# A change to a kernel

A Trainium2 kernel in raw Bass. Each change is traced through the code before it is run; then its result is given, and at the end why.

## The inputs

From the reference program:

~~~python
D_MODEL = 2048
BATCH = 1
SEQ = 512
DEPTH = 1
CHUNK = 64
WINDOW = 128
WIN_CHUNKS = WINDOW // CHUNK
HEAD_DIM = 64
ATTN_WIDTH = D_MODEL // 2
N_Q_HEADS = ATTN_WIDTH // HEAD_DIM
N_KV_HEADS = 2
Q_PER_KV = N_Q_HEADS // N_KV_HEADS
KV_WIDTH = N_KV_HEADS * HEAD_DIM
POOL_WIDTH = D_MODEL - ATTN_WIDTH
POOL_WINDOWS = (2, 4, 8, 16)
N_POOL_GROUPS = len(POOL_WINDOWS)
POOL_GROUP = POOL_WIDTH // N_POOL_GROUPS
MIX_WIDTH = ATTN_WIDTH + POOL_WIDTH
MIX_IN = ATTN_WIDTH + 2 * KV_WIDTH + POOL_WIDTH
N_MEM = 256
X_HEADS = 4
X_HEAD_DIM = 128
X_WIDTH = X_HEADS * X_HEAD_DIM
N_GROUPS = 4
EXPERTS_PER_GROUP = 8
N_EXPERTS = N_GROUPS * EXPERTS_PER_GROUP
TOP_K = 2
D_FF_EXPERT = D_MODEL // 4
MOE_BLOCK = 128
EPS = 1e-6
NEG_INF = -1e30
kernel_name = "hybrid_swa_pool_memxattn_hmoe"
_drawn_inputs = setup_inputs
def setup_inputs(seed: int = 0) -> dict:
    key = jax.random.key(seed)
    ks = jax.random.split(key, 25)
    f32 = jnp.float32
    nrm = lambda k, shape, scale: jax.random.normal(k, shape, f32) * scale
    gain = lambda k, shape: 1.0 + 0.02 * jax.random.normal(k, shape, f32)
    L = DEPTH
    return {
        "x": nrm(ks[0], (BATCH, SEQ, D_MODEL), 1.0),
        "mem": nrm(ks[1], (BATCH, N_MEM, D_MODEL), 1.0),
        "mix_norm_g": gain(ks[2], (L, D_MODEL)),
        "w_in": nrm(ks[3], (L, D_MODEL, MIX_IN), D_MODEL ** -0.5),
        "q_norm_g": gain(ks[4], (L, HEAD_DIM)),
        "k_norm_g": gain(ks[5], (L, HEAD_DIM)),
        "sink_logits": nrm(ks[6], (L, N_Q_HEADS), 0.5),
        "pool_w": nrm(ks[7], (L, N_POOL_GROUPS, POOL_GROUP, POOL_GROUP), POOL_GROUP ** -0.5),
        "pool_scale": gain(ks[8], (L, POOL_WIDTH)),
        "w_out": nrm(ks[9], (L, MIX_WIDTH, D_MODEL), MIX_WIDTH ** -0.5),
        "xattn_norm_g": gain(ks[10], (L, D_MODEL)),
        "mem_norm_g": gain(ks[11], (L, D_MODEL)),
        "xq_w": nrm(ks[12], (L, D_MODEL, X_WIDTH), D_MODEL ** -0.5),
        "xkv_w": nrm(ks[13], (L, D_MODEL, 2 * X_WIDTH), D_MODEL ** -0.5),
        "xq_norm_g": gain(ks[14], (L, X_HEAD_DIM)),
        "xk_norm_g": gain(ks[15], (L, X_HEAD_DIM)),
        "xo_w": nrm(ks[16], (L, X_WIDTH, D_MODEL), X_WIDTH ** -0.5),
        "ffn_norm_g": gain(ks[17], (L, D_MODEL)),
        "router_group_w": nrm(ks[18], (L, D_MODEL, N_GROUPS), D_MODEL ** -0.5),
        "router_group_b": nrm(ks[19], (L, N_GROUPS), 0.01),
        "router_expert_w": nrm(ks[20], (L, N_GROUPS, D_MODEL, EXPERTS_PER_GROUP), D_MODEL ** -0.5),
        "router_expert_b": nrm(ks[21], (L, N_GROUPS, EXPERTS_PER_GROUP), 0.01),
        "expert_w_gate": nrm(ks[22], (L, N_EXPERTS, D_MODEL, D_FF_EXPERT), D_MODEL ** -0.5),
        "expert_w_up": nrm(ks[23], (L, N_EXPERTS, D_MODEL, D_FF_EXPERT), D_MODEL ** -0.5),
        "expert_w_down": nrm(ks[24], (L, N_EXPERTS, D_FF_EXPERT, D_MODEL), D_FF_EXPERT ** -0.5),
    }
def setup_inputs(seed=0):
    import zlib
    import numpy as np
    out = dict(_drawn_inputs(seed))
    spreads = {}
    factors = {'mix_norm_g': 2.712,
     'q_norm_g': 6.319,
     'k_norm_g': 8.0,
     'sink_logits': 3.421,
     'xattn_norm_g': 8.0,
     'mem_norm_g': 5.878,
     'xq_norm_g': 5.533,
     'xk_norm_g': 8.0,
     'router_group_b': 32.384,
     'router_expert_b': 47.192,
     'ffn_norm_g': 8.0}
    for name, (base, spread) in spreads.items():
        noise = np.random.default_rng([zlib.crc32(name.encode()), seed]).standard_normal(out[name].shape)
        drawn = base * np.exp(spread * noise) if base else spread * noise
        out[name] = jnp.asarray(drawn.astype(out[name].dtype))
    for name, factor in factors.items():
        out[name] = (out[name] * factor).astype(out[name].dtype)
    return out
~~~

## The kernel

This version passes the check below. Parts that the changes do not touch are left out, as marked.

~~~python
from contextlib import ExitStack
import concourse.bass as bass
from concourse import mybir
P = 128
F32 = mybir.dt.float32
I32 = mybir.dt.int32
F32R = mybir.dt.float32r
ALU = mybir.AluOpType
ACT = mybir.ActivationFunctionType
AX = mybir.AxisListType.X
ds = bass.ds
D = 2048
S = 512
NT = S // P
KD = D // P
HD = 64
# ... lines 17 to 24 left out
XD = 128
POOLT = 8
NG, EPG = 4, 8
NE = NG * EPG
FF = 512
KF = FF // P
EPS = 1e-6
NEG = -1e30
SLOTS = 64
MORE = -(-S // SLOTS) - 1
NOVER = 2 * ((2 * S // (SLOTS + 1) + 1) // 2)
NBLK = NE + NOVER
TCOL = NBLK + 2
ABSENT = 1024
ROUND = 1.5 * 2.0 ** 29
CHK = 2048
# ... lines 41 to 47 stand in the diff
NCOL = NG + NE
def hybrid_block(nc, x, mem, mix_norm_g, w_in, q_norm_g, k_norm_g, sink_logits, pool_w, pool_scale,
                 w_out, xattn_norm_g, mem_norm_g, xq_w, xkv_w, xq_norm_g, xk_norm_g, xo_w, ffn_norm_g,
                 router_group_w, router_group_b, router_expert_w, router_expert_b,
                 expert_w_gate, expert_w_up, expert_w_down, out):
    hn_dram = nc.dram_tensor("normed_rows", (S, D), F32, kind="Internal").ap()
    with ExitStack() as ctx:
        def sb(name, shape, dt=F32):
            return ctx.enter_context(nc.sbuf_tensor(name, shape, dt))
        def sem(name):
            return ctx.enter_context(nc.semaphore(name))
        with ExitStack() as shared:
            shared.enter_context(nc.sbuf_tensor("slots_0_1", [P, 2 * CHK], F32))
            in_hi = shared.enter_context(nc.sbuf_tensor("w_in_high", [P, 2, KD // 2, P], F32R))
            in_lo = shared.enter_context(nc.sbuf_tensor("w_in_low", [P, 2, KD // 2, P], F32R))
            att_lo = shared.enter_context(nc.sbuf_tensor("attention_low", [P, KD // 2, S], F32R))
# ... lines 64 to 66 left out
        with nc.sbuf_tensor("normed_low", [P, NT, KD, P], F32R) as h_lo:
            pass
        X = sb("residual", [P, NT, D])
        with nc.sbuf_tensor("mix_high", [P, KD, S], F32R) as mix_hi:
            pass
        with ExitStack() as shared:
            shared.enter_context(nc.sbuf_tensor("below_last_y_low", [P, 6144], F32))
            last_lo = shared.enter_context(nc.sbuf_tensor("last_y_low", [P, 4, 512], F32R))
        H = sb("transposed_acts", [P, KD, S])
        with ExitStack() as shared:
            shared.enter_context(nc.sbuf_tensor("below_y", [P, D], F32))
            last_hi = shared.enter_context(nc.sbuf_tensor("last_y_high", [P, 4, 512], F32R))
            y_hi = shared.enter_context(nc.sbuf_tensor("y_high", [P, 4, 512], F32R))
            spread = shared.enter_context(nc.sbuf_tensor("spread", [P, S], F32R))
            shared.enter_context(nc.sbuf_tensor("ramp_of_tokens", [P, S], F32))
            last_spread = shared.enter_context(nc.sbuf_tensor("last_spread", [P, S], F32R))
        with nc.sbuf_tensor("pool_low", [P, KD // 2, S], F32R) as pool_lo:
            pass
        PB = sb("proj_buffer", [P, NCT * S])
        with ExitStack() as shared:
# ... lines 87 to 90 left out
            shared.enter_context(nc.sbuf_tensor("below_block_tokens", [P, 96], F32))
            Bv_r = shared.enter_context(nc.sbuf_tensor("block_tokens", [P, 2 * NT, TCOL], F32R))
        with nc.sbuf_tensor("y_low", [P, 4, 512], F32R) as y_lo:
# ... lines 94 to 109 left out
        cols = sb("slot_columns", [P, 1], I32)
# ... lines 111 to 113 left out
        ps = ctx.enter_context(nc.psum_tensor("ps", [P, 8, 512], F32))
        def slot(s):
            return ring[:, s * CHK:(s + 1) * CHK]
        hs = PB[:, 0:2 * D].rearrange("p (b d) -> p b d", b=2)
# ... lines 118 to 120 left out
        wr = PB[:, 8192:8192 + KD * NCOL].rearrange("p (k c) -> p k c", c=NCOL)
        tri = PB[:, 8768:8896]
        tokf = PB[:, 8960:8960 + TCOL]
        gate = PB[:, 9024:9024 + TCOL]
# ... lines 125 to 130 left out
        vB = PB[:, 4096:5120].rearrange("p (e t c) -> p e t c", e=2, t=NT)
        spare = PB[:, 4096:6144].rearrange("p (t n) -> p t n", n=512)
        Hf = H[:, :, :].rearrange("p k s -> p (k s)")
        PTX = slot(7)[:, 0:1024]
        qn = slot(7)[:, 1024:1536].rearrange("p (h n) -> p h n", n=XD)
        junk = slot(7)[:, 1536:2048]
# ... lines 137 to 142 stand in the diff
        memx = scr[:, 0:4096].rearrange("p (t d) -> p t d", t=2)
        memT = scr[:, 4096:8192].rearrange("p (k m) -> p k m", m=NM)
        sqm = scr[:, 8192:9216]
        rtm = scr[:, 9216:10240]
        bias = scr[:, 0:3072].rearrange("p (h n) -> p h n", n=WIN)
        Ssb = scr[:, 3072:4608].rearrange("p (h n) -> p h n", n=WIN)
# ... lines 149 to 161 left out
        G_MIX, G_XAT, G_MEM, G_FFN = 0, KD, 2 * KD, 3 * KD
        G_POOL = 4 * KD
        G_Q, G_K, G_XQ, G_XK = (G_POOL + POOLT + j for j in range(4))
        landed = [sem(f"landed{s}") for s in range(NSLOT)]
        used = sem("chunks_used")
# ... lines 167 to 268 left out
        xsT_ready = sem("xsT_ready")
        gu_copied = sem("gu_copied")
        gu_turned = sem("gu_turned")
        sil_ready = sem("sil_ready")
        act_ready = sem("act_ready")
        y_act = sem("y_act")
# ... lines 275 to 280 stand in the diff
        stored = sem("stored")
        act_link = sem("act_link")
        dve_link = sem("dve_link")
        pool_link = sem("pool_link")
        xkv_v = xkv_w[0].rearrange("(k p) n -> p k n", p=P)
        w_in_v = w_in[0].rearrange("(k p) n -> p k n", p=P)
# ... lines 287 to 291 left out
        OUT_ORDER = (2, 3, 0, 1)
        for half in range(2):
            for c in range(4):
                early.append((9 + len(early) % 3, xkv_v[:, 4 * c:4 * c + 4, half * XW:(half + 1) * XW], XW))
# ... lines 296 to 299 left out
        for n, ct in enumerate([8] + list(range(8)) + list(range(9, NCT))):
# ... lines 301 to 311 left out
        SEQ_XO = len(early)
        for c in range(4):
            early.append((8 + c, xo_v[:, c:c + 1, :], D))
        UE = SEQ_XO - 1
# ... lines 316 to 318 left out
        early_loads = [sum(1 for e in early if e[0] == s) for s in range(NSLOT)]
# ... lines 320 to 324 left out
        def chunk_landed(eng, n):
            eng.wait_ge(landed[early[n][0]], 16 * (loads_before[n] + 1))
# ... lines 327 to 341 left out
        carve([("m1", (NT, NG + 1)), ("m2", (NT, NG + 1)), ("cand", (NT * (NG + 1), EPG)), ("ti", (NT, NG + 1)),
# ... lines 343 to 346 left out
               ("inside", (NT, NE)), ("beyond", (NT, NE)), ("place", (NT, NE)), ("sel", (2, NT, NE)), ("at", (2, NT)),
# ... lines 348 to 352 left out
        block = ctx.enter_context(nc.Block())
        gate_v = expert_w_gate[0].rearrange("e (p c k) n -> e p c (k n)", c=2, k=8)
        up_v = expert_w_up[0].rearrange("e (p c k) n -> e p c (k n)", c=2, k=8)
        down_v = expert_w_down[0].rearrange("e (p c f) n -> e p c (f n)", c=2, f=2)
        def expert_unit(e, u):
# ... lines 358 to 363 stand in the diff
            return (4, 0, 2, 6, 8, 10)[u]
        def unit(u):
            return ring[:, unit_slot(u) * CHK:(unit_slot(u) + 2) * CHK]
        @block.sync
        def _(sp):
            for t in range(2):
                sp.dma_start(memx[:, t, :], mem[0, t * P:(t + 1) * P, :]).then_inc(mem_in[t], 16)
            for n, (s, src, width) in enumerate(early):
                if n in (2, 3):
                    for t in range(2 * n - 4, 2 * n - 2):
                        sp.dma_start(X[:, t, :], x[0, t * P:(t + 1) * P, :]).then_inc(x_in[t], 16)
                if n == SEQ_OUT + 1:
                    sp.wait_ge(halves_used, HALVES_IN)
                if n == SEQ_OUT + 3:
                    for t in range(NT):
                        sp.dma_start(X[:, t, :], x[0, t * P:(t + 1) * P, :]).then_inc(x_again, 16)
                if n == SEQ_XO:
                    sp.wait_ge(halves_used, HALVES_IN + 32)
                last = [m for m in range(n) if early[m][0] == s]
                if last:
                    sp.wait_ge(used, last[-1] + 1)
                sp.dma_start(slot(s).rearrange("p (k n) -> p k n", n=width), src).then_inc(landed[s], 16)
            for u in range(6):
                if u == 1:
                    sp.wait_ge(used, SEQ_XQ + 2)
                if u == 2:
                    sp.wait_ge(xq_done, NT)
                if u == 3:
                    sp.wait_ge(o_done, 28)
                    sp.wait_ge(parts_done, 32)
                sp.dma_start(unit(u), expert_unit(0, u)).then_inc(landed[unit_slot(u)], 16)
            def load_extra(j):
                at = j % 2 * CHK
                for buf in extra[j]:
                    n = buf.shape[1]
                    sp.dma_start(buf, expert_unit(EXTRA, j // 2)[:, at:at + n]).then_inc(extra_in, 16)
                    at += n
            sp.wait_ge(hn_stored[1], 32)
            sp.wait_ge(h_turned, 56)
            load_extra(0)
            sp.wait_ge(logits_done, 1)
            load_extra(1)
            load_extra(2)
            sp.wait_ge(table_ready, 1)
            load_extra(3)
            def load_units(e, b, which):
                for u in which:
                    sp.wait_ge(used, b * 6 + (UE - 6 + u + 1))
                    sp.dma_start(unit(u), expert_unit(e, u)).then_inc(landed[unit_slot(u)], 16)
            def load_expert(e, b):
                load_units(e, b, range(6))
            for half in range(2):
                for u in range(2):
                    if half == 0:
                        sp.wait_ge(first_used, u + 1)
                    else:
                        sp.wait_ge(used, UE + u + 1)
                    sp.dma_start(unit(u)[:, half * CHK:(half + 1) * CHK], expert_unit(1, u)[:, half * CHK:(half + 1) * CHK]
                                 ).then_inc(landed[unit_slot(u)], 16)
            load_units(1, 1, range(2, 6))
            for b in range(2, EXTRA):
                load_units(b, b, range(6))
# ... lines 426 to 438 stand in the diff
                sp.dma_start(out[0, t * P:(t + 1) * P, side * 1024:(side + 1) * 1024],
                             X[:, t, side * 1024:(side + 1) * 1024]).then_inc(stored, 16)
            sp.wait_ge(stored, 16 * 2 * NT)
        @block.gpsimd
        def _(pool):
# ... lines 444 to 455 left out
            link(g.tensor_scalar(io64[:, :], io[:, :], float(SLOTS), None, ALU.mult))
# ... lines 457 to 463 left out
            for i in range(4 * NT):
                t, b = i // 4, i % 4
                pool.wait_ge(h_hi_ready, i + 1)
                g.tensor_tensor(h_lo[:, t, 4 * b:4 * b + 4, :], whole[:, i % 2, :].rearrange("p (k n) -> p k n", n=P),
                                mix_hi[:, 4 * b:4 * b + 4, t * P:(t + 1) * P].bitcast(F32),
                                ALU.subtract).then_inc(h_lo_ready, 1)
            pool.wait_ge(kx_ready, 2)
            pool.wait_ge(used, 8)
# ... lines 472 to 497 left out
            for h in range(NH):
# ... lines 499 to 502 left out
                g.tensor_scalar(part, part, -slope, None, ALU.mult).then_inc(bias_reset, 1)
            pool.wait_ge(ramp_ready, 1)
            for i in range(8):
# ... lines 506 to 518 left out
                g.tensor_tensor(u, wsum[:, c, 16:528], u, ALU.subtract).then_inc(d_ready, 1)
                pool.wait_ge(d_ready, i + 1)
            pool.wait_ge(used, SEQ_POOL + 1)
# ... lines 522 to 524 left out
            for grp in range(NG):
                pool.dma_start(wr[:, :, grp * EPG:(grp + 1) * EPG],
                               router_expert_w[0, grp].rearrange("(p k) e -> p k e", k=KD)).then_inc(router_in, 16)
            pool.dma_start(wr[:, :, NE:NCOL], router_group_w[0].rearrange("(p k) e -> p k e", k=KD)).then_inc(router_in, 16)
# ... lines 529 to 539 left out
            def gather(pair):
# ... lines 541 to 545 left out
                else:
                    wait_past(pool, xs_turned, turned_)
                    g.tensor_copy(cols[:, 0:1], tokf[:, ds(column, 1)]).then_inc(idx_copied, 1)
# ... lines 549 to 561 left out
            more = pool.value_load(meta[0:1, NOVER:NOVER + 1], min_val=0, max_val=NOVER)
# ... lines 563 to 567 left out
        def _(act):
# ... lines 569 to 589 left out
            def root_of(T):
                act.wait_ge(ssq_done, T + 1)
                a.activation(stat[:, 1, T:T + 1], stat[:, 0, T:T + 1], ACT.Sqrt, bias=eps[:, 0:1],
                             scale=1.0 / D).then_inc(root_done, 1)
# ... lines 594 to 625 left out
            for b in range(2):
                act.wait_ge(xk_ss, b + 1)
                a.activation(rtm[:, b * 512:(b + 1) * 512], ps[:, b, :], ACT.Sqrt, bias=eps[:, 0:1],
                             scale=1.0 / XD).then_inc(xk_root, 1)
# ... lines 630 to 645 left out
            def root(n):
# ... lines 647 to 649 left out
                a.activation(rt[:, n % 2, :], ps[:, (n - 1) % 4, :], ACT.Sqrt, bias=eps[:, 0:1],
                             scale=1.0 / HD).then_inc(q_root, 1)
# ... lines 652 to 701 left out
            def pool_high(m):
                if m < 7:
                    act.wait_ge(pool_done, m + 1)
                else:
                    act.wait_ge(used, SEQ_POOL + 1)
                a.activation(mix_hi[:, 8 + m, :], ps[:, POOL_BANKS[m % 3], :], ACT.Copy,
                             scale=gT[:, G_POOL + m:G_POOL + m + 1]).then_inc(pool_hi_ready, 1)
            def attention_high(i):
# ... lines 710 to 712 left out
                a.activation(mix_hi[:, part[0], part[1]], a_raw[:, part[0], part[1]], ACT.Copy).then_inc(att_hi_ready, 1)
            def weights_high(u):
# ... lines 715 to 719 left out
                a.activation(w_hi[:, (u + 2) % 4], chunk(n, 512)[:, 2 * (u % 2):2 * (u % 2) + 2, :],
                             ACT.Copy).then_inc(w_hi_ready, 1)
# ... lines 722 to 748 left out
            def query_squares(t):
# ... lines 750 to 756 left out
                a.activation(qstat[:, 1, t, :], qstat[:, 0, t, :], ACT.Sqrt, bias=eps[:, 0:1],
                             scale=1.0 / XD).then_inc(xq_root, 1)
# ... lines 759 to 766 left out
            def probs_out(t):
                act.wait_ge(xp_turned, 2 * t + 1)
                a.activation(PTX[:, 0:512], ps[:, 6, :], ACT.Copy).then_inc(xpt_act, 1)
# ... lines 770 to 775 left out
            def scaled_rows(t):
# ... lines 777 to 782 left out
                for m in range(4):
                    k = 4 * ((m + 2) % 4)
                    a.activation(hs[:, t % 2, :].rearrange("q (k p) -> q k p", p=P)[:, k:k + 4, :],
                                 X[:, t, :].rearrange("q (p k) -> q k p", k=KD)[:, k:k + 4, :], ACT.Copy,
                                 scale=stat[:, 2, 10 + t:11 + t]).then_inc(rows_ready, 1)
# ... lines 788 to 810 left out
            a.activation(tri_r[:, :], tri, ACT.Copy).then_inc(rounded_ready, 1)
            a.activation(ones_r[:, :], ones[:, :], ACT.Copy).then_inc(rounded_ready, 1)
            a.activation(M_r[:, NT, :], io[:, 0:NE], ACT.Copy, scale=0.0).then_inc(rounded_ready, 1)
            cross_squares(3)
            root_of(13)
            scaled_rows(3)
            a.activation(sm[:, 4, 0:1], eps[:, 0:1], ACT.Exp)
            act.wait_ge(gmax_done, 1)
# ... lines 819 to 837 stand in the diff
            with act.Fori(1, NE // 2 - 1) as it:
                b = it * 2
                block_act(b, 0)
                block_act(b + 1, 1)
            more = act.value_load(meta[0:1, NOVER:NOVER + 1], min_val=0, max_val=NOVER)
            with act.If(more > 0):
                with act.Fori(NE // 2 - 1, NBLK // 2) as it:
                    b = it * 2
# ... lines 846 to 853 stand in the diff
            links = [0]
            def link(ins):
                links[0] += 1
                ins.then_inc(dve_link, 1)
                dve.wait_ge(dve_link, links[0])
            def wide(ap, *shape):
                return ap.broadcast_to(list(shape))
            def scale_front(T, rows):
# ... lines 862 to 864 left out
                v.tensor_scalar(rows, rows, stat[:, 2, T:T + 1], None, ALU.mult).then_inc(front_scaled, 1)
# ... lines 866 to 868 left out
            def turned(T, dstT, at, gcol):
                for b in range(4):
                    dve.wait_ge(h_turned, T * 4 + b + 1)
                    v.tensor_tensor(dstT[:, 4 * b:4 * b + 4, at:at + P],
                                    ps[:, b, :].rearrange("p (k n) -> p k n", n=P),
                                    wide(gT[:, gcol + 4 * b:gcol + 4 * b + 4].unsqueeze(2), P, 4, P),
                                    ALU.mult).then_inc(hT_ready, 1)
# ... lines 876 to 880 left out
            for t in range(2):
                for b in range(4):
                    dve.wait_ge(h_turned, t * 4 + b + 1)
                    v.tensor_tensor(memT[:, 4 * b:4 * b + 4, t * P:(t + 1) * P],
                                    ps[:, 4 * t + b, :].rearrange("p (k n) -> p k n", n=P),
                                    wide(gT[:, G_MEM + 4 * b:G_MEM + 4 * b + 4].unsqueeze(2), P, 4, P),
                                    ALU.mult).then_inc(hT_ready, 1)
            def rows_turned(t):
                for b in range(4):
# ... lines 890 to 893 left out
                    v.tensor_tensor(whole[:, i % 2, :].rearrange("p (k n) -> p k n", n=P),
                                    ps[:, b, :].rearrange("p (k n) -> p k n", n=P),
                                    wide(gT[:, G_MIX + 4 * b:G_MIX + 4 * b + 4].unsqueeze(2), P, 4, P),
                                    ALU.mult).then_inc(hT_ready, 1)
# ... lines 898 to 904 left out
            for b in range(2):
                dve.wait_ge(xk_root, b + 1)
                link(v.reciprocal(rtm[:, b * 512:(b + 1) * 512], rtm[:, b * 512:(b + 1) * 512]))
                v.scalar_tensor_tensor(out=kx[:, 2 * b:2 * b + 2, :].rearrange("p h n -> p (h n)"),
                                       in0=ps[:, 4 + b, :], scalar=gT[:, G_XK:G_XK + 1],
                                       in1=rtm[:, b * 512:(b + 1) * 512],
                                       op0=ALU.mult, op1=ALU.mult).then_inc(kx_ready, 1)
            rows_turned(3)
            def cut_tile(v_, s, half):
# ... lines 914 to 917 left out
                v.tensor_tensor(in_lo[:, half], raw, in_hi[:, half].bitcast(F32), ALU.subtract).then_inc(w_lo_ready, 1)
# ... lines 919 to 929 left out
            def normed_keys():
# ... lines 931 to 933 left out
                for g in range(2):
                    half = slice(g * HD, (g + 1) * HD)
# ... lines 936 to 945 left out
            def normed_queries(n):
                dve.wait_ge(q_root, n + 1)
                link(v.reciprocal(rt[:, n % 2, :], rt[:, n % 2, :]))
                v.scalar_tensor_tensor(out=proj[:, n - 1, :], in0=ps[:, 4 + (n - 1) % 4, :], scalar=gT[:, G_Q:G_Q + 1],
                                       in1=rt[:, n % 2, :], op0=ALU.mult, op1=ALU.mult).then_inc(q_ready, 1)
# ... lines 951 to 963 left out
            def softmax_top(i):
# ... lines 965 to 970 left out
                for n, j in enumerate(SCORE_BANKS):
                    dve.wait_ge(scores_done, 4 * i + n + 1)
                    v.scalar_tensor_tensor(out=Ssb[:, 2 * j:2 * j + 2, :],
                                           in0=ps[:, j, 0:2 * WIN].rearrange("p (h n) -> p h n", n=WIN),
                                           scalar=HD ** -0.5, in1=bias[:, 8 * g + 2 * j:8 * g + 2 * j + 2, :],
                                           op0=ALU.mult, op1=ALU.add).then_inc(scores_read, 1)
# ... lines 977 to 1198 left out
            v.tensor_tensor(M_r[:, 0:NT, :].rearrange("p t (g e) -> p t g e", e=EPG), of_groups("both"), gh_e,
                            ALU.mult).then_inc(picks, 1)
# ... lines 1201 to 1203 left out
            v.tensor_tensor(r["gs"], L[:, :, NE:NCOL], wide(r["m1"][:, :, NG].unsqueeze(2), P, NT, NG),
                            ALU.subtract).then_inc(gmax_done, 1)
# ... lines 1206 to 1219 left out
            link(v.tensor_tensor(r["place"], r["beyond"], r["inside"], ALU.add))
# ... lines 1221 to 1230 left out
            v.tensor_tensor(Bv_r[:, :, :].rearrange("p (k t) c -> p k t c", k=2), r["one"].rearrange("p (k t) c -> p k t c", k=2),
                            wide(tok[:, :].unsqueeze(1).unsqueeze(3), P, 2, NT, TCOL), ALU.mult).then_inc(block_onehot, 1)
# ... lines 1233 to 1238 left out
            v.tensor_scalar(cols[0:SLOTS, :], ps[0:SLOTS, 4, 0:1], float(ABSENT), None, ALU.add).then_inc(first_ids, 1)
            v.tensor_scalar(cols[SLOTS:P, :], ps[0:SLOTS, 4, 1:2], float(ABSENT), None, ALU.add).then_inc(first_ids, 1)
# ... lines 1241 to 1243 left out
            link(v.tensor_tensor(r["w"][:, 0], r["gg"], r["w"][:, 1], ALU.mult))
            link(v.tensor_tensor(r["w"][:, 1], r["w"][:, 0], r["et"], ALU.mult))
            v.tensor_tensor(r["Bw"], r["one"], wide(r["w"].rearrange("p k t -> p (k t)").unsqueeze(2), P, 2 * NT, TCOL),
                            ALU.mult).then_inc(gates_onehot, 1)
# ... lines 1248 to 1251 left out
            link(v.tensor_scalar(r["ev"][:, NOVER:NOVER + 1], r["upto"][:, NE - 1:NE], 1.0 / SLOTS, None, ALU.mult))
            link(v.tensor_copy(meta, r["ev"][0:1, :]))
            dve.wait_ge(gates_done, 1)
            link(v.tensor_copy(gate[0:SLOTS, :], ps[0:SLOTS, 5, 0:TCOL]))
            v.tensor_copy(gate[SLOTS:P, :], ps[0:SLOTS, 5, 0:TCOL]).then_inc(table_ready, 1)
            def turn_evac(pair):
                for q in range(4):
                    dve.wait_ge(xs_turned, pair * 4 + (q + 1))
                    v.tensor_tensor(xsT[:, 4 * q:4 * q + 4, :],
                                    ps[:, TURN_BANKS[q], :].rearrange("p (k n) -> p k n", n=P),
                                    wide(gF[:, 4 * q:4 * q + 4].unsqueeze(2), P, 4, P),
                                    ALU.mult).then_inc(xsT_ready, 1)
            def add_part_of(i, bank, done, signal):
                t, side = part_of(i)
                dve.wait_ge(part_done, done)
                part = X[:, t, side * 1024:(side + 1) * 1024]
                v.tensor_tensor(part, ps[:, bank:bank + 2, :].rearrange("p b n -> p (b n)"), part,
                                ALU.add).then_inc(signal, 1)
# ... lines 1270 to 1278 stand in the diff
                dve.wait_ge(y_act, b * 2 + (side + 1))
                v.scalar_tensor_tensor(out=low[par * SLOTS:(par + 1) * SLOTS, 2 * side:2 * side + 2, :], in0=ps[rows, 4:6, :],
                                       scalar=gate[rows, ds(b, 1)],
                                       in1=high[par * SLOTS:(par + 1) * SLOTS, 2 * side:2 * side + 2, :].bitcast(F32),
                                       op0=ALU.mult, op1=ALU.subtract).then_inc(y_dve, 1)
            def block_dve(b, par, pair):
                if par == 0 and pair is not None:
                    add_parts(pair * 8 - 8, 0)
                gated(b)
                if par == 0 and pair is not None:
                    add_parts(pair * 8 - 8, 1)
                if par == 1:
                    turn_evac(1 if pair is None else pair + 1)
                    v.tensor_scalar(spread[:, :], tramp, tokf[:, ds(b - 1, 1)], None, ALU.is_equal).then_inc(spread_ready, 1)
                for side in range(2):
                    y_rest(b, par, side, y_hi, y_lo)
# ... lines 1295 to 1308 stand in the diff
            block_dve(0, 0, None)
            block_dve(1, 1, None)
            with dve.Fori(1, NE // 2 - 1) as it:
                b = it * 2
                block_dve(b, 0, it)
                block_dve(b + 1, 1, it)
            more = dve.value_load(meta[0:1, NOVER:NOVER + 1], min_val=0, max_val=NOVER)
            with dve.If(more > 0):
                with dve.Fori(NE // 2 - 1, NBLK // 2) as it:
# ... lines 1318 to 1320 left out
                for half in range(2):
                    add_parts(4 * NBLK - 8, half, last=True)
            with dve.If(more < 1):
                last_blocks()
        @block.tensor
        def _(pe):
            mm, turn = nc.tensor.matmul, nc.tensor.transpose
# ... lines 1328 to 1330 left out
            def turn_tile(T, rows, first):
# ... lines 1332 to 1338 left out
            def memory_keys(c):
                chunk_landed(pe, c)
                w = chunk(c, XW)
                for kk in range(4):
                    k = 4 * c + kk
                    for f in range(XH):
                        ins = mm(ps[:, 4 + f // 2, (f % 2) * NM:(f % 2 + 1) * NM], w[:, kk, f * P:(f + 1) * P],
                                 memT[:, k, :], start=(k == 0 and f % 2 == 0), stop=(k == KD - 1),
                                 skip_group_check=True)
                ins.then_inc(used, 1)
            def memory_values(c):
# ... lines 1350 to 1356 left out
                ins.then_inc(used, 1)
# ... lines 1358 to 1371 left out
            for b in range(2):
                mm(ps[:, b, :], ones[:, :], sqm[:, b * 512:(b + 1) * 512], start=True, stop=True).then_inc(xk_ss, 1)
# ... lines 1374 to 1380 left out
            def col_tile(n, bank, between=None):
                for half in range(2):
                    pe.wait_ge(w_hi_ready, n * 2 + (half + 1))
                    pe.wait_ge(w_lo_ready, n * 2 + (half + 1))
                    for kk in range(KD // 2):
                        k = half * (KD // 2) + kk
                        high_k = mix_hi[:, k, :].rearrange("p (t n) -> p t n", n=P)
                        for part, (w_, h_) in enumerate(((in_hi, high_k), (in_hi, h_lo[:, :, k, :]), (in_lo, high_k))):
                            ins = mm(ps[:, bank, :].rearrange("p (t n) -> p t n", n=P), w_[:, half, kk, :], h_, start=(k == 0 and part == 0),
                                     stop=(k == KD - 1 and part == 2))
                            if half == 1 and kk == 0 and part == 0:
                                ins.then_inc(used, 1)
# ... lines 1393 to 1395 left out
            def head_sums(n, bank, b):
                pe.wait_ge(q_sq, n + 1)
                mm(ps[:, bank, :], blk[:, :], sq[:, b, :], start=True, stop=True).then_inc(q_ss, 1)
# ... lines 1399 to 1413 left out
            def scores(i):
                t, g = i // 2, i % 2
                for m in (0, 4, 1, 5, 2, 6, 3, 7):
                    hp = slice(m // 4 * HD, (m // 4 + 1) * HD)
                    for at, n, col in WINDOW[m % 2]:
                        ins = mm(ps[:, m // 2, (m % 2) * WIN + at:(m % 2) * WIN + at + n],
                                 proj[hp, 4 * g + m % 4, t * P:(t + 1) * P],
                                 kdup[hp, g, t * P + col:t * P + col + n], start=True, stop=True,
                                 skip_group_check=True)
# ... lines 1423 to 1486 left out
            def out_products(n, t, u):
                c, half = OUT_ORDER[u // 2 % 4], u % 2
# ... lines 1489 to 1578 left out
            def xvalues(t):
# ... lines 1580 to 1585 left out
                for h in range(XH):
                    for m in range(2):
                        ins = mm(ps[:, 3, h * P:(h + 1) * P], vx[:, m, h * P:(h + 1) * P],
                                 PTX[:, (2 * h + m) * P:(2 * h + m + 1) * P], start=(m == 0), stop=(m == 1),
                                 skip_group_check=True)
# ... lines 1591 to 1669 left out
            mm(ps[:, 5, 0:(NT + 1) * NE], tri_r[:, :], M_r[:, :, :].rearrange("p t e -> p (t e)"), start=True, stop=False,
               skip_group_check=True)
            for t in range(NT):
                later = NT - t
                ins = mm(ps[:, 5, (t + 1) * NE:(NT + 1) * NE].rearrange("p (t e) -> p t e", e=NE), ones_r[:, :],
                         M_r[:, t, :].unsqueeze(1).broadcast_to([P, later, NE]), start=False, stop=(t == NT - 1),
                         skip_group_check=True)
# ... lines 1677 to 1689 left out
            def turn_rows(pair):
                rows = pair * 16 + 16
                if not isinstance(pair, int):
                    rows = pe.to_reg(rows)
                pe.wait_ge(gathered, rows)
# ... lines 1695 to 1699 left out
            def expert_landed(b, u):
                s = unit_slot(u)
                if isinstance(b, int) and b == EXTRA and u < 2:
                    pe.wait_ge(extra_in, 16 * 5)
                else:
                    loads = 1
                    if u < 2 and not (isinstance(b, int) and b < 1):
                        loads += 1
                    if u < 2 and not (isinstance(b, int) and b < EXTRA):
                        loads -= 1
                    pe.wait_ge(landed[s], b * 16 + 16 * (early_loads[s] + loads))
            def gate_up_weights(b, u, kk):
                if isinstance(b, int) and b == EXTRA and u < 2:
                    parts = extra[2 * u + kk // 4]
                    each = 4 // len(parts)
                    return parts[kk % 4 // each].rearrange("p (k n) -> p k n", n=FF)[:, kk % each, :]
                return unit(u).rearrange("p (k n) -> p k n", n=FF)[:, kk, :]
            def spread_matmuls(i, bank, onehot, high, low, start=True, stop=True):
                t, side = part_of(i)
                for y in (high, low):
                    for n in range(2):
                        ins = mm(ps[:, bank + n, :], onehot[:, t * P:(t + 1) * P], y[:, 2 * side + n, :],
                                 start=(start and y is high), stop=(stop and y is low))
                return ins
            def spread_parts(before, half, last=False):
                for i in range(4 * half, 4 * half + 4):
                    if i >= 2:
                        if last:
                            pe.wait_ge(sum_ready, i - 1)
                        else:
                            pe.wait_ge(part_added, before + (i - 1))
                    spread_matmuls(i, (6, 2)[i % 2], spread, y_hi, y_lo).then_inc(part_done, 1)
            def last_pair(blocks):
                pe.wait_ge(y_dve, 2 * blocks)
# ... lines 1734 to 1752 stand in the diff
                                ins.then_inc(used, 1)
            def turn_gu(b):
                pe.wait_ge(gu_copied, b + 1)
# ... lines 1756 to 1768 stand in the diff
                        ins = mm(ps[half, 4 + n % 2, :], act_t[:, f * SLOTS:(f + 1) * SLOTS],
                                 w[:, n * 512:(n + 1) * 512], start=(f == 0), stop=(f == KF - 1), skip_group_check=True)
                    if f % 2 == 1:
                        ins.then_inc(used, 1)
            def block_pe(b, par, pair):
                gate_up(b, par)
                if par == 1:
                    if pair is not None:
                        pe.wait_ge(part_added, pair * 8)
                    turn_rows(1 if pair is None else pair + 1)
                behind = par == 0 and pair is not None
                if behind:
                    pe.wait_ge(y_dve, b * 2)
                    pe.wait_ge(spread_ready, pair)
                    spread_parts(pair * 8 - 8, 0)
                turn_gu(b)
                if behind:
                    spread_parts(pair * 8 - 8, 1)
# ... lines 1787 to 1818 stand in the diff
            block_pe(1, 1, None)
            block_pe(2, 0, 1)
            block_pe(3, 1, 1)
            with pe.Fori(2, NE // 2 - 1) as it:
                b = it * 2
                block_pe(b, 0, it)
                block_pe(b + 1, 1, it)
            more = pe.value_load(meta[0:1, NOVER:NOVER + 1], min_val=0, max_val=NOVER)
            with pe.If(more > 0):
                with pe.Fori(NE // 2 - 1, NBLK // 2) as it:
# ... lines 1829 to 1832 left out
            with pe.If(more < 1):
                last_blocks()
_INS = ['x', 'mem', 'mix_norm_g', 'w_in', 'q_norm_g', 'k_norm_g', 'sink_logits', 'pool_w', 'pool_scale', 'w_out',
        'xattn_norm_g', 'mem_norm_g', 'xq_w', 'xkv_w', 'xq_norm_g', 'xk_norm_g', 'xo_w', 'ffn_norm_g',
        'router_group_w', 'router_group_b', 'router_expert_w', 'router_expert_b', 'expert_w_gate',
        'expert_w_up', 'expert_w_down']
_OUTS = [((1, S, D), 'float32')]
# ... lines 1840 to 1857 left out
~~~

## The check

Each version is built for the chip and then run in the instruction-level simulator with its race detector on. The run must end, and the outputs must be finite and agree with the reference within bounds. A version can fail by a data race, a semaphore race, a deadlock, NaN or inf, wrong values, a read of memory that it has not written, or a refusal by the build. The simulator fills memory that was never written with NaN and refuses most reads of bytes that still belong to an earlier tile.

## Change 1, to the kernel above

~~~diff
--- before.py
+++ after.py
@@ -41,7 +41,7 @@
 TURN_BANKS = (2, 3, 6, 7)
 POOL_BANKS = (4, 6, 7)
 SCORE_BANKS = (0, 2, 1, 3)
-LAST_BANKS = (6, 2, 0)
+LAST_BANKS = (6, 2, 4)
 NSLOT = 12
 EXTRA = 3
 NA = 4
@@ -137,6 +137,7 @@
         xsT = Hf[:, 0:KD * P].rearrange("p (k n) -> p k n", n=P)
         extra = [[PB[:, 2048:4096]], [Hf[:, 4096:6144]], [Hf[:, 6144:8192]], [Hf[:, 3072:4096], PB[:, 7168:8192]]]
         act_t = Hf[:, 2048:2048 + KF * SLOTS]
+        last_act_t = Hf[:, 3072:3072 + KF * SLOTS]
         sil = Hf[:, 2304:2304 + KF * SLOTS]
         gu = Hf[:, 2560:2560 + FF]
         scr = ring[:, NA * CHK:NSLOT * CHK]
@@ -275,6 +276,8 @@
         y_dve = sem("y_dve")
         tramp_ready = sem("token_ramp_ready")
         spread_ready = sem("spread_ready")
+        last_rows_in = sem("last_rows_in")
+        last_down = sem("last_down_half_done")
         part_done = sem("part_done")
         part_added = sem("part_added")
         sum_ready = sem("sum_ready")
@@ -358,6 +361,9 @@
             if u < 4:
                 return (gate_v, up_v)[u % 2][ds(e, 1), :, u // 2, :].rearrange("e p m -> p (e m)")
             return down_v[ds(e, 1), :, u - 4, :].rearrange("e p m -> p (e m)")
+        LAST_UNITS = [(e, u) for e in (NE - 2, NE - 1) for u in range(4)]
+        LAST_UNITS += [(e, u) for e in (NE - 2, NE - 1) for u in (4, 5)]
+        last_down_v = expert_w_down[0, NE - 1].rearrange("(p f) n -> p f n", f=KF)
         def part_of(i):
             return i % NT, i // NT
         def unit_slot(u):
@@ -426,13 +432,28 @@
             load_units(EXTRA + 1, EXTRA, range(2))
             load_units(EXTRA, EXTRA, range(2, 6))
             load_units(EXTRA + 1, EXTRA + 1, range(2, 6))
-            with sp.Fori(EXTRA + 2, NE) as b:
+            with sp.Fori(EXTRA + 2, NE - 2) as b:
                 load_expert(b, b)
             more = sp.value_load(meta[0:1, NOVER:NOVER + 1], min_val=0, max_val=NOVER)
             with sp.If(more > 0):
+                with sp.Fori(NE - 2, NE) as b:
+                    load_expert(b, b)
                 with sp.Fori(0, NOVER) as j:
                     e = sp.value_load(meta[0:1, ds(j, 1)], min_val=0, max_val=NE - 1)
                     load_expert(e, j + NE)
+            with sp.If(more < 1):
+                for k, (e, u) in enumerate(LAST_UNITS):
+                    s = unit_slot(k % 6)
+                    sp.wait_ge(used, (NE - 2) * 6 + (UE - 6 + k + 1))
+                    if e < NE - 1 or u < 4:
+                        sp.dma_start(unit(k % 6), expert_unit(e, u)).then_inc(landed[s], 16)
+                        continue
+                    cols = unit(k % 6).rearrange("p (f n) -> p f n", n=1024)
+                    rows = KF if u == 4 else 2
+                    sp.dma_start(cols[:, 0:rows, :], last_down_v[:, 0:rows, (u - 4) * 1024:(u - 3) * 1024]
+                                 ).then_inc(landed[s], 16)
+                    if u == 5:
+                        sp.dma_start(cols[:, 2:KF, :], last_down_v[:, 2:KF, 1024:D]).then_inc(last_rows_in, 16)
             for i in range(2 * NT):
                 t, side = part_of(i)
                 sp.wait_ge(sum_ready, i + 1)
@@ -819,19 +840,23 @@
             a.activation(rq["eg"], rq["gs"], ACT.Exp).then_inc(gexp_done, 1)
             act.wait_ge(top_done, 1)
             a.activation(rq["et"], rq["dt"], ACT.Exp).then_inc(texp_done, 1)
-            def block_act(b, par, high=y_hi):
-                act.wait_ge(used, b * 6 + (UE + 4))
+            def gate_act(b, units=4):
+                act.wait_ge(used, b * 6 + (UE + units))
                 a.activation(gu.rearrange("q (f p) -> q f p", p=P), ps[:, 0, :].rearrange("q (p f) -> q f p", f=KF),
                              ACT.Copy).then_inc(gu_copied, 1)
                 act.wait_ge(gu_turned, b + 1)
                 wait_past(act, act_ready, b)
                 a.activation(sil.rearrange("p (f n) -> p f n", n=SLOTS), guT[:, :, 0:SLOTS],
                              ACT.Silu).then_inc(sil_ready, 1)
-                act.wait_ge(used, b * 6 + (UE + 6))
+            def down_act(b, par, high=y_hi, units=6):
+                act.wait_ge(used, b * 6 + (UE + units))
                 for side in range(2):
                     rows = slice(side * SLOTS, (side + 1) * SLOTS)
                     a.activation(high[par * SLOTS:(par + 1) * SLOTS, 2 * side:2 * side + 2, :], ps[rows, 4:6, :], ACT.Copy,
                                  scale=gate[rows, ds(b, 1)]).then_inc(y_act, 1)
+            def block_act(b, par):
+                gate_act(b)
+                down_act(b, par)
             act.wait_ge(table_ready, 1)
             block_act(0, 0)
             block_act(1, 1)
@@ -846,8 +871,15 @@
                     block_act(b, 0)
                     block_act(b + 1, 1)
             with act.If(more < 1):
-                block_act(NE - 2, 0, last_hi)
-                block_act(NE - 1, 1, last_hi)
+                gate_act(NE - 2)
+                gate_act(NE - 1, units=2)
+                down_act(NE - 2, 0, last_hi, units=10)
+                for half in range(2):
+                    act.wait_ge(last_down, half + 1)
+                    for side in range(2):
+                        rows = slice(side * SLOTS, (side + 1) * SLOTS)
+                        a.activation(last_hi[SLOTS:P, 2 * half + side, :], ps[rows, half, :], ACT.Copy,
+                                     scale=gate[rows, NE - 1:NE]).then_inc(y_act, 1)
         @block.vector
         def _(dve):
             v = nc.vector
@@ -1270,9 +1302,9 @@
             def add_parts(added, half, last=False):
                 for i in range(4 * half, 4 * half + 4):
                     add_part_of(i, (6, 2)[i % 2], added + (i + 1), sum_ready if last else part_added)
-            def gated(b):
+            def gated(b, dst=act_t):
                 dve.wait_ge(sil_ready, b + 1)
-                v.tensor_tensor(act_t.rearrange("p (f n) -> p f n", n=SLOTS), sil.rearrange("p (f n) -> p f n", n=SLOTS),
+                v.tensor_tensor(dst.rearrange("p (f n) -> p f n", n=SLOTS), sil.rearrange("p (f n) -> p f n", n=SLOTS),
                                 guT[:, :, SLOTS:2 * SLOTS], ALU.mult).then_inc(act_ready, 1)
             def y_rest(b, par, side, high, low):
                 rows = slice(side * SLOTS, (side + 1) * SLOTS)
@@ -1295,14 +1327,32 @@
             def last_blocks():
                 b, added = NE - 2, 4 * NE - 16
                 v.tensor_scalar(last_spread[:, :], tramp, tokf[:, b:b + 1], None, ALU.is_equal).then_inc(spread_ready, 1)
-                for par in range(2):
-                    gated(b + par)
-                    add_part_of(3 + 2 * par, 6, added + 2 * par + 1, part_added)
-                    add_part_of(4 + 2 * par, 2, added + 2 * par + 2, part_added)
+                def part_before(i):
+                    add_part_of(i, (6, 2)[i % 2], added + i + 1, part_added)
+                for i in range(3):
+                    part_before(i)
+                gated(b)
+                for i in range(3, 7):
+                    part_before(i)
+                gated(b + 1, last_act_t)
+                part_before(7)
+                for side in range(2):
+                    y_rest(b, 0, side, last_hi, last_lo)
+                def last_rest(half):
                     for side in range(2):
-                        y_rest(b + par, par, side, last_hi, last_lo)
-                for i in range(2 * NT):
-                    add_part_of(i, LAST_BANKS[i % 3], added + 4 + i + 1, sum_ready)
+                        rows = slice(side * SLOTS, (side + 1) * SLOTS)
+                        dve.wait_ge(y_act, 2 * NE - 2 + 2 * half + side + 1)
+                        v.scalar_tensor_tensor(out=last_lo[SLOTS:P, 2 * half + side, :], in0=ps[rows, half, :],
+                                               scalar=gate[rows, NE - 1:NE],
+                                               in1=last_hi[SLOTS:P, 2 * half + side, :].bitcast(F32),
+                                               op0=ALU.mult, op1=ALU.subtract).then_inc(y_dve, 1)
+                def last_part(i):
+                    add_part_of(i, LAST_BANKS[i % 3], added + 8 + i + 1, sum_ready)
+                last_rest(0)
+                last_part(0)
+                last_rest(1)
+                for i in range(1, 2 * NT):
+                    last_part(i)
             dve.wait_ge(table_ready, 1)
             dve.wait_ge(tramp_ready, 1)
             turn_evac(0)
@@ -1734,19 +1784,23 @@
                 pe.wait_ge(spread_ready, blocks // 2)
                 for half in range(2):
                     spread_parts(0, half, last=True)
-            def gate_up(b, par):
+            def gate_up(b, par, place=None, between=None):
                 if par == 0:
                     pe.wait_ge(xsT_ready, b * 2 + 4)
                 wait_past(pe, gu_copied, b)
                 for c in range(2):
+                    if c == 1 and between is not None:
+                        between()
                     for kk in range(8):
                         k = 8 * c + kk
                         for side in range(2):
-                            u = 2 * c + side
+                            e, u = b, 2 * c + side
+                            if place is not None:
+                                e, u = NE - 2 + (place + u) // 6, (place + u) % 6
                             if kk == 0:
-                                expert_landed(b, u)
+                                expert_landed(e, u)
                             ins = mm(ps[side * SLOTS:(side + 1) * SLOTS, 0, :], xsT[:, k, par * SLOTS:(par + 1) * SLOTS],
-                                     gate_up_weights(b, u, kk), start=(k == 0), stop=(k == KD - 1), skip_group_check=True)
+                                     gate_up_weights(e, u, kk), start=(k == 0), stop=(k == KD - 1), skip_group_check=True)
                             if isinstance(b, int) and b == 0 and c == 0 and kk == 3:
                                 ins.then_inc(first_used, 1)
                             if kk == 7:
@@ -1756,13 +1810,15 @@
                 for f in range(KF):
                     ins = turn(guT[:, f, :], gu[:, f * P:(f + 1) * P], ident[:, :])
                 ins.then_inc(gu_turned, 1)
-            def down(b):
+            def down(b, place=None):
                 pe.wait_ge(act_ready, b + 1)
                 wait_past(pe, y_dve, b * 2)
                 for f in range(KF):
-                    u = 4 + f // 2
+                    e, u = b, 4 + f // 2
+                    if place is not None:
+                        e, u = NE - 2 + (place + f // 2) // 6, (place + f // 2) % 6
                     if f % 2 == 0:
-                        expert_landed(b, u)
+                        expert_landed(e, u)
                     w = unit(u)[:, f % 2 * D:(f % 2 + 1) * D]
                     for n in (0, 2, 1, 3):
                         half = slice(n // 2 * SLOTS, (n // 2 + 1) * SLOTS)
@@ -1787,32 +1843,48 @@
                 down(b)
             def last_blocks():
                 b, added = NE - 2, 4 * NE - 16
-                for par in range(2):
-                    gate_up(b + par, par)
-                    if par == 0:
-                        pe.wait_ge(y_dve, 2 * b)
-                        pe.wait_ge(spread_ready, b // 2)
-                    pe.wait_ge(part_added, added + 2 * par - 1)
-                    spread_matmuls(3 + 2 * par, 6, spread, y_hi, y_lo).then_inc(part_done, 1)
-                    turn_gu(b + par)
-                    pe.wait_ge(part_added, added + 2 * par)
-                    spread_matmuls(4 + 2 * par, 2, spread, y_hi, y_lo).then_inc(part_done, 1)
-                    down(b + par)
-                for i in range(3):
-                    if i < 2:
-                        pe.wait_ge(part_added, added + 3 + i)
-                    spread_matmuls(i, LAST_BANKS[i], spread, y_hi, y_lo, stop=False)
-                pe.wait_ge(spread_ready, b // 2 + 1)
+                def part_before(i):
+                    pe.wait_ge(part_added, added + i - 1)
+                    spread_matmuls(i, (6, 2)[i % 2], spread, y_hi, y_lo).then_inc(part_done, 1)
+                def first_parts():
+                    pe.wait_ge(y_dve, 2 * b)
+                    pe.wait_ge(spread_ready, b // 2)
+                    part_before(0)
+                    part_before(1)
+                def next_parts():
+                    part_before(4)
+                    part_before(5)
+                gate_up(b, 0, place=0, between=first_parts)
+                part_before(2)
+                turn_gu(b)
+                part_before(3)
+                gate_up(b + 1, 1, place=4, between=next_parts)
+                part_before(6)
+                pe.wait_ge(act_ready, b + 1)
+                turn_gu(b + 1)
+                part_before(7)
+                down(b, place=8)
+                pe.wait_ge(act_ready, NE)
+                for half in range(2):
+                    for f in range(KF):
+                        if f == 0:
+                            expert_landed(NE - 1, 4 + half)
+                        if half == 1 and f == 2:
+                            pe.wait_ge(last_rows_in, 16)
+                        w = unit(4 + half)[:, f * 1024:(f + 1) * 1024]
+                        for side in range(2):
+                            ins = mm(ps[side * SLOTS:(side + 1) * SLOTS, half, :], last_act_t[:, f * SLOTS:(f + 1) * SLOTS],
+                                     w[:, side * 512:(side + 1) * 512], start=(f == 0), stop=(f == KF - 1),
+                                     skip_group_check=True)
+                    ins.then_inc(last_down, 1)
+                pe.wait_ge(spread_ready, NE // 2)
+                pe.wait_ge(part_added, added + 8)
                 for i in range(2 * NT):
-                    side = part_of(i)[1]
                     if i >= 3:
                         pe.wait_ge(sum_ready, i - 2)
-                    if i == 7:
-                        spread_matmuls(i, LAST_BANKS[i % 3], spread, y_hi, y_lo, stop=False)
                     if i % NT == 0:
-                        pe.wait_ge(y_dve, 2 * b + 2 + side + 1)
-                    spread_matmuls(i, LAST_BANKS[i % 3], last_spread, last_hi, last_lo,
-                                   start=(3 <= i < 7)).then_inc(part_done, 1)
+                        pe.wait_ge(y_dve, 2 * NE - 2 + 2 * (i // NT) + 2)
+                    spread_matmuls(i, LAST_BANKS[i % 3], last_spread, last_hi, last_lo).then_inc(part_done, 1)
             keep_busy(8)
             turn_rows(0)
             block_pe(0, 0, None)
~~~

### Trace

1. The diff, hunk by hunk.
 - `LAST_BANKS` becomes (6, 2, 4).
 - `last_act_t = Hf[:, 3072:3328]` is new.
 - Semaphores `last_rows_in` and `last_down` are new.
 - `LAST_UNITS` (12 entries) and `last_down_v` are new.
 - SP: the expert loop stops at NE-2. Experts 30 and 31 load either in the `more > 0` branch or by the new `more < 1` list.
 - ACT: `block_act` is split. The tail runs gate 30, gate 31, down 30, then two halves from banks 0 and 1.
 - DVE: `gated` gains `dst`, and the tail is reordered with `last_rest` and `last_part`.
 - PE: `gate_up` and `down` gain `place`. The tail runs gate_up 30, gate_up 31, down 30, down 31 in halves, then eight parts.

2. Unit slots and `used`. Write base = UE+180 (after blocks 0..29). SP waits for base-6+k+1.
 - k=0 waits for base-5, which is unit 0 of block 29; k=5 waits for base, its last unit.
 - k=6 (slot 4) waits for base+1, the first increment of gate_up 30. k=8 waits for base+3.
 - k=10 waits for base+5 and k=11 for base+6, the first two units of gate_up 31.
 - PE increments are 4 (gate_up 30), 4 (gate_up 31), 2 (down 30), so each wait names the previous reader of the same slot pair.

3. Does PE read the unit SP put there?
 - `place=4`: u=0 gives (30,4), which is k=4, holding expert 31 unit 0. u=2 gives (31,0), which is k=6, holding expert 31 unit 2.
 - `place=8`: (31,2) and (31,3) are k=8 and 9, holding expert 30 units 4 and 5.
 - The tail reads (31,4) and (31,5), k=10 and 11.
 - `expert_landed(e, u)` counts 16 per load of the slot; k=6 is that slot's second tail load and matches e=31. For u<2 the `loads` adjustments cancel at both 30 and 31.

4. The split last loads. `cols` is [128,4,1024], and `last_down_v` uses row 4p+f, the same as `(p c f)` with c=2, f=2. For k=10, rows=KF, so one DMA carries all. For k=11, rows 0..1 raise `landed` and rows 2..3 raise `last_rows_in`; PE waits for 16 at `half == 1 and f == 2`. Each partial DMA has its own semaphore. The assignment makes `cols` local to the SP function, which does not read the outer `cols`.

5. Other branch. With `more > 0`, SP loads experts 30 and 31 in block order and then the extra blocks. PE there uses `place=None`, and `e, u = b, ...` reproduces the old indices.

6. Pair-14 parts, with added=112. Earlier pairs 0..13 leave `part_done` and `part_added` at 112.
 - i=0 (bank 6) waits for 111, the previous pair's part 6. i=1 (bank 2) waits for 112. i=2 waits for 113, i=7 for 118: always part i-2.
 - Can the row transposes still hold banks 2, 3, 6, 7? `gate_up(30, 0)` first waits `xsT_ready` 64, the end of their evacuation.
 - `first_parts` also waits `y_dve` 60 and `spread_ready` 15. These matmuls interrupt bank 0's open group only with other banks, so its written-bits stay.

7. Deadlock walk.
 - PE issues parts 0 and 1, finishes gate_up 30, and issues part 2 once DVE added part 0.
 - ACT copies `gu` at base+4. PE turns it, then issues part 3 after part 1 is added.
 - DVE runs `gated(30)` after the Silu, so `act_ready` is 31.
 - Inside gate_up 31, part 4 needs part 2 added. Part 5 needs part 3, which DVE adds after `gated(30)`; that needs only turn_gu 30, already issued.
 - ACT `gate_act(31, units=2)` waits for 31*6+UE+2 = base+8, the end of gate_up 31.
 - PE part 6 needs part 4, and part 7 needs part 5. DVE adds parts 5 and 6 before `gated(31)`; both precede turn_gu 31 or need no result of it.
 - Down 30 reaches base+10, exactly what `units=10` asks of ACT. No cycle so far.

8. Reuse of bank 0, `gu`, `sil` and the turned gate/up bank.
 - gate_up 31 needs `gu_copied` past 30's copy through `wait_past(pe, gu_copied, b)`. The body of `wait_past` is left out; its uses read as a wait for that count.
 - ACT's second write of `gu` follows its own wait for `gu_turned` 31.
 - turn_gu 31 writes `guT` after the new `pe.wait_ge(act_ready, b + 1)`, so after DVE's read, and the Silu precedes that through `sil_ready`.
 - `sil` is rewritten after `act_ready` 31.

9. Is `last_act_t` free? It sits above `gu` (2560..3072) and below the y-low overlay; `last_lo` begins 6144 elements into the region after `X`, which is `H`. The only printed earlier user is the fourth `extra` load, read in block 3. DVE writes all 256 columns before `act_ready` 32, and PE waits `pe.wait_ge(act_ready, NE)`. Down 30 may still read `act_t`, which stays untouched.

10. Last down in banks 0 and 1. Bank 1 is taken to hold `guT`, whose definition is left out. `act_ready` 32 implies `gated(31)` read `guT`, after the Silu, after ACT's copy of bank 0. Both banks are therefore free whichever holds it. The side halves occupy different quadrants, so each `start` clears only its own bits. `last_down` rides on the final matmul of each half, and matmuls complete in order.

11. ACT against DVE on one bank. `last_rest` waits `y_act` 62+2*half+side+1: 63, 64, 65, 66. Down 30 gives 61 and 62, the halves give 63..66. DVE on rows 0..63 may overlap ACT on rows 64..127 of bank 0: different quadrants, which the Trainium skill's page on PSUM allows. Chunk `2*half+side` receives columns (2*half+side)*512, matching the matmul slices.

12. Operand legality. `last_rest` has one PSUM tensor and an SBUF tensor at partition 64, with a pointer scalar at 0 or 64. Does the scalar offset get refused? `y_rest` with par=1, side=0 is this very operand set and already built and ran here, so no new form appears.

13. Final eight parts. i=0 waits `part_added` 120 (all of pair 14) and `y_dve` 64: y_rest 30 gives 61 and 62, `last_rest(0)` gives 63 and 64, covering chunks 0 and 1 of both blocks. i=4 waits 66. Bank 4 at i=2 is clear because `y_dve` passed 62 after ACT and DVE read banks 4 and 5. i=3 reuses bank 6 after `sum_ready` 1. DVE waits `part_done` 120+i+1, matching. `last_part(0)` stands before `last_rest(1)`, yet PE's i=0 needs only 64, so nothing circles. Every matmul starts and stops its own group.

14. Same-engine order on `X`: DVE's second add to a part follows PE's wait for `part_added` 120 and then `part_done`, so it is ordered by semaphores. SP stores part i only after `sum_ready` i+1, issued once per part. Each pair is added once: pair 14 by the first eight, pair 15 by the last.

15. Weighing. No fault emerged. The riskiest new access is PE overwriting banks 0 and 1 with the last down products, closed by `pe.wait_ge(act_ready, NE)`; next is the out-of-pattern ring loading, closed by the matching `used` counts. Residual doubt rests in omitted definitions. The forecast is a pass.

Verdict before the run: it passes the check (chance of passing: 88 in 100).

### Result

The version passed the check. It also gave the right result on a Trainium2 chip.

## Why change 1 passed

A near version failed with a semaphore race:

~~~text
SemaphoreRace: PE (I-6849) waits for semaphore $110 landed10 >= 576, which can be met by SP (I-403) (incremented it to 576) and also by SP (I-404) (incremented it to 592): on hardware the wait may pass after either.
~~~

From that version to this one:

~~~diff
--- before.py
+++ after.py
@@ -277,4 +277,5 @@
         tramp_ready = sem("token_ramp_ready")
         spread_ready = sem("spread_ready")
+        last_rows_in = sem("last_rows_in")
         last_down = sem("last_down_half_done")
         part_done = sem("part_done")
@@ -449,7 +450,9 @@
                         continue
                     cols = unit(k % 6).rearrange("p (f n) -> p f n", n=1024)
-                    for rows in ((slice(0, KF),) if u == 4 else (slice(0, 2), slice(2, KF))):
-                        sp.dma_start(cols[:, rows, :], last_down_v[:, rows, (u - 4) * 1024:(u - 3) * 1024]
-                                     ).then_inc(landed[s], 16)
+                    rows = KF if u == 4 else 2
+                    sp.dma_start(cols[:, 0:rows, :], last_down_v[:, 0:rows, (u - 4) * 1024:(u - 3) * 1024]
+                                 ).then_inc(landed[s], 16)
+                    if u == 5:
+                        sp.dma_start(cols[:, 2:KF, :], last_down_v[:, 2:KF, 1024:D]).then_inc(last_rows_in, 16)
             for i in range(2 * NT):
                 t, side = part_of(i)
@@ -1868,5 +1871,5 @@
                             expert_landed(NE - 1, 4 + half)
                         if half == 1 and f == 2:
-                            pe.wait_ge(landed[unit_slot(5)], (NE - 1) * 16 + 16 * (early_loads[unit_slot(5)] + 2))
+                            pe.wait_ge(last_rows_in, 16)
                         w = unit(4 + half)[:, f * 1024:(f + 1) * 1024]
                         for side in range(2):
~~~

It holds because the two DMAs of the last unit raise different semaphores. For k=11 (`u == 5`) SP moves rows 0 and 1 with `.then_inc(landed[s], 16)` and rows 2 and 3 with `.then_inc(last_rows_in, 16)`. PE reads f=0 after `expert_landed(NE - 1, 4 + half)` and f=2 after `pe.wait_ge(last_rows_in, 16)`.

The near version let both DMAs raise `landed[s]`. `unit_slot(5)` is 10, so this is the message's landed10. The wait of `expert_landed(31, 5)` is 31*16 + 16*(early_loads + 1) = 576, which makes `early_loads` 4. The message has I-403 reaching 576 and I-404 reaching 592; those are likely the two row DMAs in that order. Nothing orders them, so a wait for 576 can be met by increments of the second while the first has rows outstanding.

The rule is in the message ("on hardware the wait may pass after either") and in the Trainium skill's DMA page: a DMA's 16 arrives as separate engine increments, so two DMAs in flight need two semaphores when a wait is to count only one of them. Now landed10 goes from 560 to 576 by one DMA only, and `last_rows_in` has one producer. Stale weights on a chip in the near version: not run.

The trace in hindsight. The forecast was right. Step 4 decided it: "Each partial DMA has its own semaphore" is exactly what the near version lacked, though step 15 ranks the bank 0 and 1 reuse as riskiest.

Step 9 is false in "The only printed earlier user is the fourth `extra` load": `mix_hi`, allocated after `X` and then released, covers the same 8192 elements as `H`, and `attention_high` writes into it. Its uses come far earlier, so the verdict stands.

Step 8 rested on the omitted body of `wait_past`, step 10 on the omitted `guT`; the pass settles both for these inputs in the simulator.

Step 12 leaves out that the skill's VectorE page has the compiler back end refuse such unequal SBUF starts; the version nevertheless built.

Step 13 is false in "Every matmul starts and stops its own group": in `spread_matmuls` the matmul with `high` starts a bank's group and the one with `low` stops it. What holds is that each call starts and stops its own groups, so the verdict stands.

To carry over. When a change splits one load into two DMAs so that a consumer can start on the first part, check that each part raises its own semaphore, or that the second part's increments are ordered after the first part's or after the wait: otherwise a threshold on a shared one can be met by increments of the other part.
